# Q and K transposes taken two heads at a time, with Q put back in row order while it is copied out of PSUM

A Trainium2 kernel in Tile, reviewed for correctness before it was run.

## The reference

~~~python
import numpy as np
def setup_inputs():
    batch, heads, seq, dim = 8, 12, 512, 64
    depth = int(np.log2(seq))
    return {
        "Q": np.random.randn(batch, heads, seq, dim).astype(np.float32),
        "K": np.random.randn(batch, heads, seq, dim).astype(np.float32),
        "V": np.random.randn(batch, heads, seq, dim).astype(np.float32),
    }
def reference(Q: np.ndarray, K: np.ndarray, V: np.ndarray) -> np.ndarray:
    batch, heads, seq, dim = Q.shape
    scale = 1.0 / np.sqrt(dim)
    mask = np.zeros((seq, seq))
    for i in range(seq):
        mask[i, i] = 1
        parent = i
        while parent > 0:
            parent = (parent - 1) // 2
            mask[i, parent] = 1
    scores = np.einsum('bhqd,bhkd->bhqk', Q, K) * scale
    scores = scores + (1 - mask) * (-1e9)
    weights = np.exp(scores - np.max(scores, axis=-1, keepdims=True))
    weights = weights / (np.sum(weights, axis=-1, keepdims=True) + 1e-10)
    return np.einsum('bhqk,bhkd->bhqd', weights, V).astype(np.float32)
import numpy as _np_drawn
_drawn = setup_inputs
def setup_inputs():
    _np_drawn.random.seed(105976188)
    return _drawn()
~~~

## The kernel before

This version passed the check below.

~~~python
from contextlib import ExitStack
import numpy as np
import ml_dtypes
import concourse.bass as bass
import concourse.tile as tile
from concourse import bass_utils, mybir
from concourse._compat import with_exitstack
BIG = 2.0 ** 30
KORD = ((1, 2), (1, 3), (2, 1), (0, 1), (2, 2), (2, 3), (1, 0), (2, 0),
        (3, 0), (0, 0), (3, 2), (3, 3), (1, 1), (3, 1), (0, 2), (0, 3))
K1 = 6
XW = (12, 0, 2, 10)
KCOL = {blk: 32 * (n // 2) + 288 * (n % 2) for n, blk in enumerate(KORD)}
def _meets(t, p):
    return 1 - t if t < 2 and p < 64 else t
def _tile(first):
    return [4 * (32 * r + x) + t for t, r in KORD[first:first + 4]
            for x in range(32)]
def _bits_code(nbits, key, query):
    k = np.zeros((2 * nbits, len(key)))
    q = np.zeros((2 * nbits, len(query)))
    for i in range(nbits):
        for v in range(2):
            for r, x in enumerate(key):
                k[2 * i + v, r] = x is not None and (x >> i) & 1 == v
            for c, x in enumerate(query):
                q[2 * i + v, c] = x is None or (x >> i) & 1 != v
    return k, q
def _path_code(nbits, key, query):
    def path(n):
        m = n + 1
        return [int(x) for x in bin(m)[3:]]
    k = np.zeros((2 * nbits, len(key)))
    q = np.zeros((2 * nbits, len(query)))
    for i in range(nbits):
        for v in range(2):
            for r, n in enumerate(key):
                a = path(n)
                k[2 * i + v, r] = i < len(a) and a[i] == v
            for c, n in enumerate(query):
                a = path(n)
                q[2 * i + v, c] = not (i < len(a) and a[i] == v)
    return k, q
def _codes(S, P):
    anc = np.zeros((S, S), dtype=bool)
    for i in range(S):
        anc[i, i] = True
        q = i
        while q > 0:
            q = (q - 1) // 2
            anc[i, q] = True
    key1 = _tile(K1)
    qry1 = [4 * p + t for t in range(4) for p in range(P)]
    k1, q1 = _path_code(7, key1, qry1)
    cols, keys, low, high = [], [], [], []
    for t in range(4):
        for p in range(32, P):
            n = 4 * p + t
            kx = _tile(XW[_meets(t, p)])
            cols.append(n)
            keys.append(kx)
            for half, to in ((range(64), low), (range(64, P), high)):
                see = [r for r in half if anc[n, kx[r]]]
                assert len(see) <= 1
                to.append(see[0] % 64 if see else None)
    ka, qa = _bits_code(6, [r if r < 64 else None for r in range(P)], low)
    kb, qb = _bits_code(6, [r - 64 if r >= 64 else None for r in range(P)], high)
    kx_, qx = np.concatenate([ka, kb]), np.concatenate([qa, qb])
    seen = np.zeros((S, S), dtype=int)
    ok = k1.T @ q1 == 0
    for c, n in enumerate(qry1):
        for r in range(P):
            seen[n, key1[r]] += ok[r, c]
    ok = kx_.T @ qx == 0
    for c, n in enumerate(cols):
        for r in range(P):
            if ok[r, c]:
                seen[n, keys[c][r]] += 1
    assert (seen == anc).all()
    def rows(a):
        z = np.zeros((32, a.shape[1]))
        z[0:len(a)] = a
        return z
    return np.concatenate(
        [rows(k1), rows(-BIG * q1), rows(kx_), rows(-BIG * qx)], axis=1
    )
@with_exitstack
def kernel_body(
    ctx: ExitStack,
    tc: tile.TileContext,
    Q: bass.AP,
    K: bass.AP,
    V: bass.AP,
    out: bass.AP,
):
    nc = tc.nc
    B, H, S, D = Q.shape
    P = nc.NUM_PARTITIONS
    assert (S, D) == (512, 64) and H % 2 == 0
    T = 4
    HP = H // 2
    VW = D + 2
    scale = float(1.0 / np.sqrt(D))
    fp32 = mybir.dt.float32
    bf16 = mybir.dt.bfloat16
    AF = mybir.ActivationFunctionType
    ALU = mybir.AluOpType
    PSUM = bass.MemoryType.PSUM
    kput = []
    for t in range(T):
        o = sorted(range(T), key=lambda r: KCOL[t, r])
        at = [KCOL[t, r] for r in o]
        assert at[3] - at[2] == at[1] - at[0]
        kput.append((o, at))
    eye = np.eye(P)
    mats = [eye] + [
        np.concatenate([eye[:, 32 * r:32 * r + 32] for r in o], axis=1)
        for o, _ in kput
    ]
    perm_np = np.concatenate(mats, axis=1).astype(ml_dtypes.bfloat16)
    code_np = _codes(S, P).astype(ml_dtypes.bfloat16)
    perm_dram = nc.inline_tensor(perm_np, name="tree_perms")
    code_dram = nc.inline_tensor(code_np, name="tree_codes")
    consts = ctx.enter_context(tc.tile_pool(name="consts", bufs=1))
    first = consts.tile([P, 2, 2, T * D], fp32)
    for eng, src, x in ((nc.sync, K, 0), (nc.scalar, Q, 1)):
        eng.dma_start(
            out=first[:, x, :, :],
            in_=src[0, 0:2].rearrange("h (p t) d -> p h (t d)", t=T),
        )
    ptile = consts.tile([P, perm_np.shape[1]], bf16)
    nc.sync.dma_start(out=ptile[:, :], in_=perm_dram.ap())
    ctile = consts.tile([P, code_np.shape[1]], bf16)
    nc.vector.memset(ctile[:, :], 0.0)
    for p in (0, 64):
        nc.sync.dma_start(out=ctile[p:p + 32, :], in_=code_dram.ap())
    perms = [ptile[:, P * i:P * i + P] for i in range(len(mats))]
    ck1, cq1, ckx, cqx = (
        ctile[:, x:x + n]
        for x, n in ((0, 128), (128, 512), (640, 128), (768, 384))
    )
    NS = 4
    AHEAD = 12
    FIRST = (16, 18, 20, 22, 24)
    LATE = 10
    NV = 3
    NX = 3
    fix = ctx.enter_context(tc.tile_pool(name="fix", bufs=1))
    v1s = [fix.tile([P, H, VW], bf16, name=f"v1_{i}") for i in range(NV)]
    vxs = [fix.tile([P, H, T, VW], bf16, name=f"vx_{i}") for i in range(NV)]
    etxs = [fix.tile([P, 2, T, P], bf16, name=f"etx_{i}") for i in range(NX)]
    for i in range(NX):
        nc.vector.memset(etxs[i][:, :, :, 0:32], 0.0)
    for i in range(NV):
        nc.vector.memset(v1s[i][:, :, D:VW], 1.0)
        nc.vector.memset(vxs[i][:, :, :, D:VW], 1.0)
    stage = ctx.enter_context(tc.tile_pool(name="stage", bufs=NS))
    work = ctx.enter_context(tc.tile_pool(name="work", bufs=4))
    et1pool = ctx.enter_context(tc.tile_pool(name="et1pool", bufs=3))
    opool = ctx.enter_context(tc.tile_pool(name="opool", bufs=12))
    psumS = ctx.enter_context(tc.tile_pool(name="psumS", bufs=1, space=PSUM))
    psumT = ctx.enter_context(tc.tile_pool(name="psumT", bufs=1, space=PSUM))
    psumO = ctx.enter_context(tc.tile_pool(name="psumO", bufs=1, space=PSUM))
    tqs = psumT.tile([P, 2, 512], bf16)
    pairs = [(b, hp) for b in range(B) for hp in range(HP)]
    N = len(pairs)
    plan = [(0, V, 0, 0, 6), (0, Q, 0, 2, 6), (0, K, 0, 2, 6),
            (0, Q, 0, 6, 8), (0, K, 0, 6, 8), (0, V, 0, 6, H), (0, Q, 0, 8, H),
            (0, K, 0, 8, H), (0, Q, 1, 0, 4), (0, K, 1, 0, 4),
            (0, V, 1, 0, 6), (0, Q, 1, 4, 8), (0, K, 1, 4, 8), (0, V, 1, 6, H),
            (0, Q, 1, 8, H), (0, K, 1, 8, H), (0, V, 2, 0, H)]
    for b in range(2, B):
        at = HP * b - 2
        if b < 3:
            for x in range(3):
                plan += [(at + 2 * x, Q, b, 4 * x, 4 * x + 4),
                         (at + 2 * x, K, b, 4 * x, 4 * x + 4)]
        elif b < B - 1:
            plan += [(at, Q, b, 0, 8), (at, K, b, 0, 6)]
        else:
            plan += [(at, Q, b, 0, 4), (at, K, b, 0, 6), (at + 2, Q, b, 4, 8)]
        if b < B - 1:
            plan.append((at + 3, V, b + 1, 0, H))
        if b >= 3:
            plan += [(at + 3, K, b, 6, 8), (at + 4, Q, b, 8, H)]
            if b < B - 1:
                plan[-2:] = [(at + 3, Q, b, 8, H), (at + 3, K, b, 6, H)]
            else:
                plan += [(at + 4, K, b, 8, 10), (at + 5, K, b, 10, H)]
    plan.reverse()
    loaded, issued, jobs, at_pair = {}, [], [], [0]
    def wide(b, h):
        return (b, h // 4) not in ((0, 0), (0, 1), (1, 1))
    def head(i, hi):
        b, hp = pairs[i]
        if wide(b, 2 * hp):
            return 4 * (hp // 2) + 2 * hi + hp % 2
        return 2 * hp + hi
    def load(upto, most=None):
        while plan and (plan[-1][0] <= upto if most is None else len(issued) < most):
            _, src, b, h0, h1 = plan.pop()
            kind = "q" if src is Q else "k" if src is K else "v"
            if (kind, b) not in loaded:
                loaded[kind, b] = stage.tile([P, H, T * D], bf16, name=kind + "s")
            to = loaded[kind, b][:, h0:h1, :]
            if kind == "q" and wide(b, h0):
                assert all(wide(b, h) for h in range(h0, h1))
                first_row = src[b, h0]
                nc.gpsimd.dma_start(
                    out=to.rearrange("p (x a) d -> p x (a d)", a=2),
                    in_=bass.AP(
                        first_row.tensor, first_row.offset,
                        [[2 * T * D, P], [2 * S * D, (h1 - h0) // 2], [1, 2 * T * D]],
                    ),
                )
            else:
                assert kind != "q" or not any(wide(b, h) for h in range(h0, h1))
                nc.gpsimd.dma_start(
                    out=to, in_=src[b, h0:h1].rearrange("h (p t) d -> p h (t d)", t=T)
                )
            issued.append((kind, b))
            if kind == "v":
                small = spread(b, h0, h1)[1]
                jobs.append((len(issued) + (6 if b == 0 and h0 == 0 else 8), b, small))
            if jobs and jobs[0][0] <= len(issued):
                _, nb, small = jobs[0]
                assert nb < NV or at_pair[0] >= HP * (nb - NV + 1)
                n = 4 if nb < 2 else 2
                copies(small[:n], nc.gpsimd.tensor_copy)
                del small[:n]
                if not small:
                    jobs.pop(0)
    def pick(v, t0, t1):
        stop = t1 + (1 if t1 > t0 else -1)
        return v[:, :, t0:stop if stop >= 0 else None:t1 - t0, :]
    def spread(b, h0, h1):
        vs = loaded["v", b]
        v1, vx = v1s[b % NV], vxs[b % NV]
        v = vs[:, h0:h1, :].rearrange("p h (t d) -> p h t d", t=T)
        big = [
            (vx[64:P, h0:h1, 0:3:2, 0:D], v[64:P, :, 0:3:2, :]),
            (vx[0:64, h0:h1, 1:4:2, 0:D], v[64:P, :, 1:4:2, :]),
        ]
        for part, c, t0, t1 in ((0, 0, 1, 2), (32, 0, 3, 0), (64, 1, 2, 1),
                                (96, 1, 0, 3)):
            assert KORD[XW[c] + part // 32] == (t0, 1)
            assert KORD[XW[c + 2] + part // 32] == (t1, 1)
            big.append((
                vx[part:part + 32, h0:h1, c:c + 3:2, 0:D],
                pick(v[32:64], t0, t1),
            ))
        small = [
            (v1[32 * r:32 * r + 32, h0:h1, 0:D], v[0:32, :, KORD[K1 + r][0], :])
            for r in range(T)
        ]
        return big, small
    def copies(ops, eng=None):
        for o, i in ops:
            (eng or nc.vector.tensor_copy)(out=o, in_=i)
    state, ready, done, stored = {}, {}, {}, []
    def transposes(i):
        b, hp = pairs[i]
        qs, ks = loaded["q", b], loaded["k", b]
        group = wide(b, 2 * hp)
        tk = psumT.tile([P, 576], bf16)
        def put(o, src, t, mat):
            for hi in range(2):
                nc.tensor.matmul(
                    out=o[D * hi:D * hi + D], rhs=perms[mat],
                    lhsT=src[:, head(i, hi), D * t:D * t + D],
                    start=True, stop=True, is_transpose=True,
                )
        if not group:
            for t in range(T):
                put(tqs[:, i % 2, P * t:P * t + P], qs, t, 0)
        elif i % 2 == 0:
            q8 = qs[:, 2 * hp:2 * hp + 4, :].rearrange("p (x a) d -> p x (a d)", a=2)
            for t in range(2 * T):
                at = P * (t % T) + P // 2 * (t // T)
                for hi in range(2):
                    nc.tensor.matmul(
                        out=tqs[D * hi:D * hi + D, :, at:at + P // 2],
                        rhs=perms[0].rearrange("k (j p) -> k j p", j=2),
                        lhsT=q8[:, hi, D * t:D * t + D],
                        start=True, stop=True, is_transpose=True,
                    )
        for t in range(T):
            at = kput[t][1]
            if at[1] - at[0] == 32:
                step, run = at[2] - at[0], 64
            else:
                step, run = at[1] - at[0], 32
                assert at[2] - at[1] == step
            o = tk[:, at[0]:]
            o = bass.AP(o.tensor, o.offset, [list(o.ap[0]), [step, P // run], [1, run]])
            put(o, ks, t, 1 + t)
        if not group:
            qt = work.tile([P, 512], bf16)
            nc.vector.tensor_copy(out=qt[:, :], in_=tqs[:, i % 2, :])
        elif i % 2 == 0:
            qt2 = work.tile([P, 2, 512], bf16)
            nc.vector.tensor_copy(out=qt2[:, :, :], in_=tqs[:, :, :])
            ready[i], ready[i + 1] = qt2[:, 0, :], qt2[:, 1, :]
        if group:
            qt = ready.pop(i)
        kt = work.tile([P, 512], bf16)
        nc.scalar.copy(
            out=kt[:, :].rearrange("d (i j x) -> d i j x", j=2, x=32),
            in_=tk[:, :].rearrange("d (j i x) -> d i j x", j=2, x=32)[:, 0:8],
        )
        state[i] = (qt, kt)
    def used(a):
        return a.rearrange("d (t p) -> d t p", t=T)[:, :, 32:P]
    def meeting(a, c):
        if c == 0:
            return a[:, 64:192]
        if c == 1:
            return a[:, 0:384].rearrange("d (n x) -> d n x", n=2)[:, :, 0:64]
        return a[:, P * c + 32:P * c + P]
    def split(a, c):
        if c is None:
            return a.rearrange("d (t x u) -> d t x u", t=T, u=2)
        m = meeting(a, c)
        if c == 0:
            return m.rearrange("d (n x u) -> d n x u", n=2, u=2)
        if c == 1:
            return m.rearrange("d n (x u) -> d n x u", u=2)
        return m.rearrange("d (x u) -> d x u", u=2)
    def paired(a, c):
        at, dims = (
            (0, [[P, T], [1, 64]]) if c is None else
            (32, [[96, 2], [1, 32]]) if c == 0 else
            (0, [[160, 2], [1, 32]]) if c == 1 else
            (P * c + 16, [[1, 48]])
        )
        return bass.AP(a.tensor, a.offset + at, [list(a.ap[0])] + dims + [[64, 2]])
    def scores(i):
        b, hp = pairs[i]
        q_, k_ = state[i]
        st1 = psumS.tile([P, 2, 512], fp32)
        stx = psumS.tile([P, 2, 512], fp32)
        def mm(dst, lhsT, rhs, first):
            nc.tensor.matmul(
                out=dst, lhsT=lhsT, rhs=rhs, start=first, stop=True,
                skip_group_check=not first,
            )
        hb = [slice(D * hi, D * hi + D) for hi in range(2)]
        q = [q_[hb[hi], :] for hi in range(2)]
        k = [k_[hb[hi], :] for hi in range(2)]
        for hi in range(2):
            mm(st1[:, hi, :], ck1[hb[hi], :], cq1[hb[hi], :], True)
        for hi in range(2):
            key = k[hi][:, 32 * K1:32 * K1 + P]
            if wide(b, 2 * hp):
                mm(split(st1[:, hi, :], None), key, paired(q[hi], None), False)
            else:
                mm(st1[:, hi, :], key, q[hi], False)
        et1 = et1pool.tile([P, 2, 512], bf16)
        nc.scalar.activation(
            out=et1[:, :, :], in_=st1[:, :, :], func=AF.Exp, scale=scale
        )
        for hi in range(2):
            mm(used(stx[:, hi, :]), ckx[hb[hi], :], cqx[hb[hi], :], True)
        for c in range(T):
            for hi in range(2):
                key = k[hi][:, 32 * XW[c]:32 * XW[c] + P]
                to = stx[:, hi, :]
                if wide(b, 2 * hp):
                    mm(split(to, c), key, paired(q[hi], c), False)
                else:
                    mm(meeting(to, c), key, meeting(q[hi], c), False)
        etx = etxs[i % NX]
        nc.scalar.activation(
            out=etx[:, :, :, 32:P],
            in_=stx[:, :, :].rearrange("p h (t q) -> p h t q", t=T)[:, :, :, 32:P],
            func=AF.Exp, scale=scale,
        )
        state[i] = (et1, etx)
    def values(i):
        b, hp = pairs[i]
        v1, vx = v1s[b % NV], vxs[b % NV]
        et1, etx = (
            e[:, :, :] if len(e.shape) == 3 else e[:, :, :, :].rearrange(
                "p h t q -> p h (t q)")
            for e in state.pop(i)
        )
        last = i == N - 1
        if last:
            o2 = psumS.tile([P, 2, 512], fp32, name="st1")
        else:
            o2 = psumO.tile([P, 2, 512], fp32)
        full, part = [], []
        for hi in range(2):
            h = head(i, hi)
            full += [(hi, 0, P, t, et1, v1[:, h, 0:D + 1]) for t in range(T)]
        for hi in range(2):
            h = head(i, hi)
            full += [(hi, 0, P, t, etx, vx[:, h, t, 0:D + 1]) for t in (2, 3)]
            for c in range(2):
                v = vx[:, h, c, 0:D + 1]
                part += [(hi, 0, 64, 1 - c, etx, v), (hi, 64, P, c, etx, v)]
        mms = full + part
        if last:
            mms.sort(key=lambda m: m[0])
        for n, (hi, p0, p1, t, e, v) in enumerate(mms):
            nc.tensor.matmul(
                out=o2[p0:p1, hi, (D + 1) * t:(D + 1) * (t + 1)],
                lhsT=e[:, hi, P * t + p0:P * t + p1], rhs=v,
                start=hi not in (m[0] for m in mms[:n]),
                stop=hi not in (m[0] for m in mms[n + 1:]),
                skip_group_check=True,
            )
        if i % 2 == 0:
            done[i // 2] = opool.tile([P, 4, T * D], fp32, name="of")
        of = done[i // 2][:, places(i, 0, 2), :]
        o4 = o2[:, :, 0:T * (D + 1)].rearrange("p h (t x) -> p h t x", t=T)
        of4 = of.rearrange("p h (t d) -> p h t d", t=T)
        rec = work.tile([P, 2, T, 1], fp32)
        for h0, h1 in ((0, 1), (1, 2)) if last else ((0, 2),):
            nc.vector.reciprocal(
                out=rec[:, h0:h1, :, :], in_=o4[:, h0:h1, :, D:D + 1]
            )
            nc.vector.tensor_tensor(
                out=of4[:, h0:h1, :, :], in0=o4[:, h0:h1, :, 0:D],
                in1=rec[:, h0:h1, :, :].to_broadcast([P, h1 - h0, T, D]),
                op=ALU.mult,
            )
            if last:
                store((nc.sync, nc.scalar)[h0], i, h0, h1)
    def places(i, h0, h1):
        x = [head(i, hi) % 4 for hi in range(h0, h1)]
        return slice(x[0], x[-1] + 1, x[1] - x[0] if len(x) > 1 else 1)
    def store(eng, i, h0=None, h1=None):
        b, hp = pairs[i]
        at = slice(0, 4) if h0 is None else places(i, h0, h1)
        h = 4 * (hp // 2)
        eng.dma_start(
            out=out[b, h:h + 4].rearrange("h (p t) d -> p h (t d)", t=T)[:, at, :],
            in_=done[i // 2][:, at, :],
        )
        stored.append(i)
    E = mybir.EngineType
    with tc.manual_schedule(engines={E.PE, E.DVE, E.Activation, E.Pool}):
        deal = {}
        for i in range(N):
            b, hp = pairs[i]
            if i < 9:
                nb, h0, h1 = ((0, 6, H), (1, 0, 6), (1, 6, H))[i // 3]
                deal[i] = (nb, h0, h1, 2 * (i % 3), 2 * (i % 3) + 2)
            elif i < 12:
                deal[i] = (2, 0, H, 2 * (i % 3), 2 * (i % 3) + 2)
            elif b + 1 < B:
                deal[i] = (b + 1, 0, H, hp, hp + 1)
        warm = psumO.tile([P, 2, 512], fp32, name="o2")
        def keep_warm(n):
            for x in range(n):
                nc.tensor.matmul(
                    out=warm[:, x % 2, :], lhsT=perms[0], rhs=ptile[:, 0:512],
                    start=True, stop=True,
                )
        loaded["k", 0] = stage.tile([P, H, T * D], bf16, name="ks")
        load(0, 14)
        nc.scalar.copy(out=loaded["k", 0][:, 0:2, :], in_=first[:, 0, :, :])
        nc.vector.tensor_copy(out=loaded["q", 0][:, 0:2, :], in_=first[:, 1, :, :])
        keep_warm(3)
        transposes(0)
        scores(0)
        keep_warm(3)
        big = spread(0, 0, 6)[0]
        copies(big[:4])
        transposes(1)
        copies(big[4:])
        for i in range(N):
            at_pair[0] = i
            load(i + AHEAD, FIRST[i] if i < len(FIRST) else None)
            upto = i - LATE if i + AHEAD < N - 1 else i - 1
            while 2 * len(stored) + 1 <= min(upto, N - 3):
                store(nc.gpsimd, 2 * len(stored))
            if i < 2:
                values(i)
            if i == 0:
                scores(1)
            if i + 2 < N:
                transposes(i + 2)
            if 0 < i < N - 1:
                scores(i + 1)
            if i >= 2:
                values(i)
            if i == N - 2:
                store(nc.gpsimd, i, 0, 2)
            if i in deal:
                b, h0, h1, n0, n1 = deal[i]
                copies(spread(b, h0, h1)[0][n0:n1])
        assert not plan and not jobs
_INS = ['Q', 'K', 'V']
_OUTS = [((8, 12, 512, 64), 'float32')]
def kernel(**inputs):
    import numpy as _np
    import concourse.bacc as _bacc
    import concourse.tile as _tile
    from concourse import mybir as _mybir
    from concourse.bass_utils import run_bass_kernel_spmd as _run
    nc = _bacc.Bacc("TRN2", target_bir_lowering=False, num_devices=1)
    arrays, args = {}, []
    for name in _INS:
        a = _np.ascontiguousarray(inputs[name])
        if a.dtype.kind in "iu":
            a = a.astype(_np.int64)
        arrays[f"in_{name}_dram"] = a
        args.append(nc.dram_tensor(f"in_{name}_dram", a.shape, _mybir.dt.from_np(a.dtype), kind="ExternalInput").ap())
    for i, (shape, dtype) in enumerate(_OUTS):
        dt = _mybir.dt.from_np(_np.dtype(dtype))
        args.append(nc.dram_tensor(f"out_{i}_dram", shape, dt, kind="ExternalOutput").ap())
    with _tile.TileContext(nc) as tc:
        kernel_body(tc, *args)
    r = _run(nc, [arrays], core_ids=[0])
    got = tuple(r.results[0][f"out_{i}_dram"] for i in range(len(_OUTS)))
    return got[0]
~~~

## The change

Each PE transpose now takes the 64-column slices of both heads of a pair as one 128-column stationary operand and fills all 128 output partitions, which halves the number of transpose matmuls. For wide Q groups, the even/odd row interleave left by the eight-row load is undone in the VectorE copy from `tqs` to `qt2`. Score matmuls can then read Q contiguously in natural column order. The `split` and `paired` access patterns and their separate branches go away.

~~~diff
--- before.py
+++ after.py
@@ -263,28 +263,27 @@
         qs, ks = loaded["q", b], loaded["k", b]
         group = wide(b, 2 * hp)
         tk = psumT.tile([P, 576], bf16)
         def put(o, src, t, mat):
-            for hi in range(2):
-                nc.tensor.matmul(
-                    out=o[D * hi:D * hi + D], rhs=perms[mat],
-                    lhsT=src[:, head(i, hi), D * t:D * t + D],
-                    start=True, stop=True, is_transpose=True,
-                )
+            h0, h1 = head(i, 0), head(i, 1)
+            nc.tensor.matmul(
+                out=o, rhs=perms[mat],
+                lhsT=src[:, h0:h1 + 1:h1 - h0, D * t:D * t + D],
+                start=True, stop=True, is_transpose=True,
+            )
         if not group:
             for t in range(T):
                 put(tqs[:, i % 2, P * t:P * t + P], qs, t, 0)
         elif i % 2 == 0:
             q8 = qs[:, 2 * hp:2 * hp + 4, :].rearrange("p (x a) d -> p x (a d)", a=2)
             for t in range(2 * T):
                 at = P * (t % T) + P // 2 * (t // T)
-                for hi in range(2):
-                    nc.tensor.matmul(
-                        out=tqs[D * hi:D * hi + D, :, at:at + P // 2],
-                        rhs=perms[0].rearrange("k (j p) -> k j p", j=2),
-                        lhsT=q8[:, hi, D * t:D * t + D],
-                        start=True, stop=True, is_transpose=True,
-                    )
+                nc.tensor.matmul(
+                    out=tqs[:, :, at:at + P // 2],
+                    rhs=perms[0].rearrange("k (j p) -> k j p", j=2),
+                    lhsT=q8[:, :, D * t:D * t + D],
+                    start=True, stop=True, is_transpose=True,
+                )
         for t in range(T):
             at = kput[t][1]
             if at[1] - at[0] == 32:
                 step, run = at[2] - at[0], 64
@@ -298,9 +297,12 @@
             qt = work.tile([P, 512], bf16)
             nc.vector.tensor_copy(out=qt[:, :], in_=tqs[:, i % 2, :])
         elif i % 2 == 0:
             qt2 = work.tile([P, 2, 512], bf16)
-            nc.vector.tensor_copy(out=qt2[:, :, :], in_=tqs[:, :, :])
+            nc.vector.tensor_copy(
+                out=qt2[:, :, :].rearrange("d j (t p u) -> d (j t) u p", t=T, u=2),
+                in_=tqs[:, :, :].rearrange("d j (t u p) -> d (j t) u p", t=T, u=2),
+            )
             ready[i], ready[i + 1] = qt2[:, 0, :], qt2[:, 1, :]
         if group:
             qt = ready.pop(i)
         kt = work.tile([P, 512], bf16)
@@ -316,25 +318,8 @@
             return a[:, 64:192]
         if c == 1:
             return a[:, 0:384].rearrange("d (n x) -> d n x", n=2)[:, :, 0:64]
         return a[:, P * c + 32:P * c + P]
-    def split(a, c):
-        if c is None:
-            return a.rearrange("d (t x u) -> d t x u", t=T, u=2)
-        m = meeting(a, c)
-        if c == 0:
-            return m.rearrange("d (n x u) -> d n x u", n=2, u=2)
-        if c == 1:
-            return m.rearrange("d n (x u) -> d n x u", u=2)
-        return m.rearrange("d (x u) -> d x u", u=2)
-    def paired(a, c):
-        at, dims = (
-            (0, [[P, T], [1, 64]]) if c is None else
-            (32, [[96, 2], [1, 32]]) if c == 0 else
-            (0, [[160, 2], [1, 32]]) if c == 1 else
-            (P * c + 16, [[1, 48]])
-        )
-        return bass.AP(a.tensor, a.offset + at, [list(a.ap[0])] + dims + [[64, 2]])
     def scores(i):
         b, hp = pairs[i]
         q_, k_ = state[i]
         st1 = psumS.tile([P, 2, 512], fp32)
@@ -350,12 +335,9 @@
         for hi in range(2):
             mm(st1[:, hi, :], ck1[hb[hi], :], cq1[hb[hi], :], True)
         for hi in range(2):
             key = k[hi][:, 32 * K1:32 * K1 + P]
-            if wide(b, 2 * hp):
-                mm(split(st1[:, hi, :], None), key, paired(q[hi], None), False)
-            else:
-                mm(st1[:, hi, :], key, q[hi], False)
+            mm(st1[:, hi, :], key, q[hi], False)
         et1 = et1pool.tile([P, 2, 512], bf16)
         nc.scalar.activation(
             out=et1[:, :, :], in_=st1[:, :, :], func=AF.Exp, scale=scale
         )
@@ -364,12 +346,9 @@
         for c in range(T):
             for hi in range(2):
                 key = k[hi][:, 32 * XW[c]:32 * XW[c] + P]
                 to = stx[:, hi, :]
-                if wide(b, 2 * hp):
-                    mm(split(to, c), key, paired(q[hi], c), False)
-                else:
-                    mm(meeting(to, c), key, meeting(q[hi], c), False)
+                mm(meeting(to, c), key, meeting(q[hi], c), False)
         etx = etxs[i % NX]
         nc.scalar.activation(
             out=etx[:, :, :, 32:P],
             in_=stx[:, :, :].rearrange("p h (t q) -> p h t q", t=T)[:, :, :, 32:P],
~~~

## The check

The check is the build for the chip, then a run in the instruction-level simulator with its race detector on. The run must end, and the outputs must be finite and agree with the reference within bounds. The ways it can end:

A. it passes
B. a data race: two accesses to the same memory (SBUF, PSUM or DRAM) that nothing orders, a PSUM bank conflict among them
C. a semaphore race: a wait that different increments can meet, or an increment or clear that is not ordered with a wait and can change what the wait sees
D. deadlock or hang: instructions wait on each other for ever, whether the build finds the cycle, the simulator stops, or the run times out
E. NaN or inf turns up in an output or on the way
F. wrong values: finite, but they differ from the reference by more than the check allows
G. a read of memory that was never written or still holds another tile's data, or an access out of bounds
H. the build refuses the kernel: no space, an operand or instruction that the hardware rules do not allow, or a check of the builder such as low-precision accumulation
I. the chip stops the program with an error

## The review, before the run

**Stationary operand of the K and narrow Q transposes.**
- `src[:, h0:h1 + 1:h1 - h0, D * t:D * t + D]` must name exactly two heads.
- Narrow pairs have h1 = h0+1, so the slice is h0:h0+2:1. Wide pairs have h1 = h0+2, so it is h0:h0+3:2. Both give two heads.
- The largest case is h0 = 9, slice 9:12:2, heads 9 and 11, inside H = 12.
- Stepped slices with the same stop arithmetic already exist, as in `c:c + 3:2`.
- Flattened, stationary column 64·hi+d lands on output partition 64·hi+d. That is the place the old `o[D * hi:D * hi + D]` wrote.

**Wide Q transposes.**
- The load puts rows 8p'..8p'+7 of head 2x on partition p' and of head 2x+1 on partition 64+p'.
- `q8[:, :, D * t:D * t + D]` is [128, 2, 64] and the output is `tqs[:, :, at:at + P // 2]`.
- Thus `tqs[64·hi+d, j, at+p']` holds head 4g+2hi+j, row 8p'+t, which is the head `head(i+j, hi)` names.
- The eight `at` values are distinct multiples of 64 up to 448. All 2×512 columns are written before the copy, so nothing stale is read.

**Reordering copy.**
- With t = t4+4u, `at` is 128·t4+64·u. The input view `(t u p)` reads column 128·t4+64·u+p'.
- The output view `(t p u)` writes column 128·t4+2p'+u. The row is 4(2p'+u)+t4, so that is natural column 128·t4+p with p = 2p'+u.
- Both views are [128, 8, 2, 64]. Merging `(j t)` is legal because the j step 512 equals 4·128 in both tiles. It keeps the operand to four dimensions, as other copies here already use.

**Scores.**
- `meeting(q[hi], c)` and plain `q[hi]` now serve both cases.
- Check c = 0: the old `paired` read 32+96n+x+64u, which is p' = 32..63 of t=0 and p' = 0..31 of t=1. In natural order these are columns 64..191, which `a[:, 64:192]` reads.
- For c = 1, the columns are 0..63 and 192..255 on both sides.
- Narrow pairs already ran this branch. No use of `split` or `paired` remains.

**PSUM.**
- Banks: `st1` 2, `stx` 2, `tk` 1, `tqs` 1, `o2` 2, total eight, unchanged.
- The Trainium skill's PSUM page says 2-byte transposes write aligned pairs. Runs here are 32, 64 or 128 elements long at even starts, so every pair is whole.
- These transposes overwrite and never accumulate. `tqs` and `tk` share no bank with an accumulation group.

**Ordering and reuse.**
- Tile tracks the accesses to `tqs`, `tk`, `qt2` and `kt`. No manual semaphore exists.
- The PE writes `tqs`, DVE reads it, and the next PE write waits for that read, as before.
- A K transpose may now wait on two loads at once, for example heads 4 and 6 of b=3 from the 0:6 and 6:H DMAs. Both are issued well ahead, since `load(i + AHEAD)` runs twelve pairs early. The old second matmul waited for the same load, so no new cycle appears.
- Tile names, pool depths and per-engine program order are otherwise the same.

**Numerics.** The matmuls move bf16 values through permutation matrices, so values are unchanged. The score sums use the same products and the same code bias.

**Least trusted place.** The stationary operand is now three-dimensional, [128, 2, 64] with a head step of 256 or 512. Every earlier `lhsT` was two-dimensional, so a builder that took M from one free dimension would see 64 against 128 output partitions. The SBUF page of the Trainium skill gives operands several step/count pairs after dim 0, and the free size is exactly 128. Multi-dimensional outputs and moving operands were already accepted, so acceptance is likely. The 128-column weight also becomes eligible for fast weight load, which changes no values.

Chances: A 0.86, B 0.02, C 0.01, D 0.01, E 0.01, F 0.02, G 0.01, H 0.05, I 0.01.

Forecast: A.

## The result

The version was refused by the build.

~~~text
AssertionError: matmul: the stationary operand (lhsT) lowers to [[3072, 128], [256, 2], [1, 64]], which must be a [K, M] pattern with exactly one free dimension (got 3 dims including the partition dim); slice or rearrange lhsT so its free dims merge (the compiler back end: "RHS AP can only have one free dimension")
  line 494, in kernel: kernel_body(tc, *args)
  line 445, in kernel_body: transposes(0)
  line 275, in transposes: put(tqs[:, i % 2, P * t:P * t + P], qs, t, 0)
  line 268, in put: nc.tensor.matmul(
~~~

## The repair

A later version passed the same check. Against the failing version:

~~~diff
--- before.py
+++ after.py
@@ -190,7 +190,7 @@
     plan.reverse()
     loaded, issued, jobs, at_pair = {}, [], [], [0]
     def wide(b, h):
-        return (b, h // 4) not in ((0, 0), (0, 1), (1, 1))
+        return b >= 3
     def head(i, hi):
         b, hp = pairs[i]
         if wide(b, 2 * hp):
@@ -264,12 +264,12 @@
         group = wide(b, 2 * hp)
         tk = psumT.tile([P, 576], bf16)
         def put(o, src, t, mat):
-            h0, h1 = head(i, 0), head(i, 1)
-            nc.tensor.matmul(
-                out=o, rhs=perms[mat],
-                lhsT=src[:, h0:h1 + 1:h1 - h0, D * t:D * t + D],
-                start=True, stop=True, is_transpose=True,
-            )
+            for hi in range(2):
+                nc.tensor.matmul(
+                    out=o[D * hi:D * hi + D], rhs=perms[mat],
+                    lhsT=src[:, head(i, hi), D * t:D * t + D],
+                    start=True, stop=True, is_transpose=True,
+                )
         if not group:
             for t in range(T):
                 put(tqs[:, i % 2, P * t:P * t + P], qs, t, 0)
@@ -277,12 +277,13 @@
             q8 = qs[:, 2 * hp:2 * hp + 4, :].rearrange("p (x a) d -> p x (a d)", a=2)
             for t in range(2 * T):
                 at = P * (t % T) + P // 2 * (t // T)
-                nc.tensor.matmul(
-                    out=tqs[:, :, at:at + P // 2],
-                    rhs=perms[0].rearrange("k (j p) -> k j p", j=2),
-                    lhsT=q8[:, :, D * t:D * t + D],
-                    start=True, stop=True, is_transpose=True,
-                )
+                for hi in range(2):
+                    nc.tensor.matmul(
+                        out=tqs[D * hi:D * hi + D, :, at:at + P // 2],
+                        rhs=perms[0].rearrange("k (j p) -> k j p", j=2),
+                        lhsT=q8[:, hi, D * t:D * t + D],
+                        start=True, stop=True, is_transpose=True,
+                    )
         for t in range(T):
             at = kput[t][1]
             if at[1] - at[0] == 32:
~~~

## Which parts matter

Each of these was run through the same check:

- only the part of the repair at lines 193 to 193 (from `return (b, h // 4) not in ((0, 0), (0, 1), (1, 1))`) of the failing version: was refused by the build, as before
- only the part of the repair at lines 267 to 272 (from `h0, h1 = head(i, 0), head(i, 1)`) of the failing version: was refused by the build, as before
- only the part of the repair at lines 280 to 285 (from `nc.tensor.matmul(`) of the failing version: was refused by the build, as before
- the repair without its part at lines 193 to 193 (from `return (b, h // 4) not in ((0, 0), (0, 1), (1, 1))`) of the failing version: passed the check
- the repair without its part at lines 267 to 272 (from `h0, h1 = head(i, 0), head(i, 1)`) of the failing version: was refused by the build, as before
- the repair without its part at lines 280 to 285 (from `nc.tensor.matmul(`) of the failing version: was refused by the build, as before

## Why

The fault is the shape of the stationary operand in the merged transposes. `put` now passes `lhsT=src[:, h0:h1 + 1:h1 - h0, D * t:D * t + D]`, which keeps the head axis: 128 partitions, 2 heads, 64 columns. For plain matmuls and transposes like these, the builder requires the stationary operand, as lowered, to be a [K, M] pattern with exactly one free dimension.

The numbers in the message follow from the layout of the staged tile.
- `stage.tile([P, H, T * D], bf16, ...)` has a row of 12 · 4 · 64 = 3072 elements, so the partition step is 3072.
- One head is T · D = 256 elements. Pair 0 is narrow, its heads are 0 and 1, and the head step is 256.
- Each head contributes a run of 64. The pattern is [[3072, 128], [256, 2], [1, 64]].

With an inner step of 1 and more than one element in each, two free dimensions merge into one when the outer step equals the inner length. Here that would need a head step of 64, and 256 is not 64. The total of 128 columns is right, but they are not one run with one step.

The refusal comes at the first transpose traced. `transposes(0)` takes the `if not group:` branch, and its first `put` has t = 0. Every t gives the same steps, so no t could have been accepted.

The wide Q branch has the same fault. `lhsT=q8[:, :, D * t:D * t + D]` walks x with a step of two heads, giving [[3072, 128], [512, 2], [1, 64]], and 512 is not 64 either. Wide K passes through `put` with the same head step of 512.

Two parts of the repair remove the fault: lines 267 to 272 and lines 280 to 285. Both restore the loop over `hi`, with `src[:, head(i, hi), D * t:D * t + D]` and `q8[:, hi, D * t:D * t + D]`. Each matmul then has a [128, 64] stationary operand and writes its own 64 partitions.

The runs show that both are needed. Either part alone was refused, and the repair without either one was refused. With only the first part, the build would next meet the wide branch at pair 4, the first pair for which `wide` is true (b = 0, head 8). The texts of those partial runs are not printed, so this order is read from the code.

The change at line 193, to `return b >= 3`, has nothing to do with the fault. Alone it was refused, and the repair without it passed. It alters which heads use the wide load, the wide head order and the grouped Q transposes and copy.

The two parts are a cure: the illegal operand is gone. The price is the saving itself, since there are again two transposes per block. The rest of the change survives in the passing versions: the reordering copy into `qt2`, the contiguous score reads, and the removal of `split` and `paired`.

A version that keeps one transpose for two heads could place the two 64-column slices next to each other in SBUF, so that the head step is 64. That is not run. The evidence does not settle what such a layout would cost.

## On a chip

Nothing would reach a chip by this path: the message refuses the operand and quotes the compiler back end's own limit, "RHS AP can only have one free dimension". No run here shows what the silicon would do with this stationary operand.

## The review in hindsight

The review named the faulty operand but chose another letter. Its least trusted place was "The stationary operand is now three-dimensional, [128, 2, 64] with a head step of 256 or 512", and it still gave H only 0.05.

The step that went wrong is "Multi-dimensional outputs and moving operands were already accepted, so acceptance is likely." It carried a permission from two operand roles to a third. It also took the general statement on the Trainium skill's SBUF page, that an operand has several step/count pairs, as a sign that the builder would accept this `lhsT`. That page describes the encoding and reports measured reads, TensorE's stationary operand among them; it does not say that the builder accepts a pattern with two free dimensions as `lhsT`.

The code offered a warning. In the version that passed, every stationary operand has one free dimension, for example `src[:, head(i, hi), ...]`, `q8[:, hi, ...]`, `ck1[hb[hi], :]`, `e[:, hi, P * t + p0:P * t + p1]`. The old wide transpose already wrote `out` and `rhs` with two free dimensions and still gave `lhsT` one `hi` index per matmul.

The review had the head steps and the 64-column run in hand. Comparing 256 and 512 with 64 would have shown that the dimensions cannot merge. "the free size is exactly 128" checked the count and not the step.

Its checks of the reordering copy and the score columns agree with the later passing versions, which keep those lines.

## What to carry to other kernels

When a change merges several matmuls or transposes into one, write out the lowered `lhsT` pattern as step and count pairs. For plain matmuls and transposes like these, its free dimensions must merge into one, which for dimensions longer than one needs the outer step to equal the inner length times the inner step; the right total column count is not enough. Do not infer what the stationary operand may look like from what `out` and `rhs` are allowed. When one illegal form appears at two sites, repair both, because the build stops at the first.
